# A change to a kernel

A Trainium2 kernel in raw Bass. Each change is traced through the code before it is run; then its result is given, and at the end why.

## The inputs

From the reference program:

~~~python
D_MODEL = 1024
BATCH = 1
SEQ = 512
DEPTH = 1
CHUNK = 64
N_MEM = 256
EPS = 1e-6
A_HEADS = 16
A_KV_HEADS = 2
A_HEAD_DIM = 64
A_GROUP = A_HEADS // A_KV_HEADS
WINDOW = 128
WIN_CHUNKS = WINDOW // CHUNK
KEY_SPAN = WIN_CHUNKS * CHUNK
REL_BUCKETS = 32
REL_MAX_DIST = WINDOW
X_HEADS = 4
X_HEAD_DIM = 128
POOL_WINDOWS = (2, 4, 8, 16)
POOL_GROUPS = len(POOL_WINDOWS)
POOL_GROUP_DIM = 128
POOL_WIDTH = POOL_GROUPS * POOL_GROUP_DIM
N_BRANCH = 3
D_FF = -(-8 * D_MODEL // 768) * 256
A_Q = A_HEADS * A_HEAD_DIM
A_KV = A_KV_HEADS * A_HEAD_DIM
X_Q = X_HEADS * X_HEAD_DIM
IN_COLS = A_Q + 2 * A_KV + X_Q + POOL_WIDTH + N_BRANCH * D_MODEL
kernel_name = "hybrid_swa_sink_pool_memxattn_block"
_drawn_inputs = setup_inputs
def setup_inputs(seed: int = 0) -> dict:
    key = jax.random.key(seed)
    ks = jax.random.split(key, 24)
    f32 = jnp.float32
    def nrm(k, shape, fan_in):
        return jax.random.normal(k, shape, f32) * (fan_in ** -0.5)
    def gain(k, shape):
        return jnp.ones(shape, f32) + 0.02 * jax.random.normal(k, shape, f32)
    L = DEPTH
    return {
        "x": jax.random.normal(ks[0], (BATCH, SEQ, D_MODEL), f32),
        "mem": jax.random.normal(ks[1], (BATCH, N_MEM, D_MODEL), f32),
        "norm_mix_pre": gain(ks[2], (L, D_MODEL)),
        "norm_mix_post": gain(ks[3], (L, D_MODEL)),
        "norm_mem": gain(ks[4], (L, D_MODEL)),
        "w_in": nrm(ks[5], (L, D_MODEL, IN_COLS), D_MODEL),
        "rel_bias": 0.1 * jax.random.normal(ks[6], (REL_BUCKETS, A_HEADS), f32),
        "attn_sinks": 0.5 * jax.random.normal(ks[7], (L, A_HEADS), f32),
        "w_mem_kv": nrm(ks[8], (L, D_MODEL, 2 * X_Q), D_MODEL),
        "w_pool_map": nrm(ks[9], (L, POOL_GROUPS, POOL_GROUP_DIM, POOL_GROUP_DIM), POOL_GROUP_DIM),
        "pool_scale": gain(ks[10], (L, POOL_WIDTH)),
        "w_branch_a": nrm(ks[11], (L, A_Q, D_MODEL), A_Q),
        "w_branch_x": nrm(ks[12], (L, X_Q, D_MODEL), X_Q),
        "w_branch_p": nrm(ks[13], (L, POOL_WIDTH, D_MODEL), POOL_WIDTH),
        "w_out": nrm(ks[14], (L, D_MODEL, D_MODEL), D_MODEL),
        "norm_ffn_pre": gain(ks[15], (L, D_MODEL)),
        "norm_ffn_post": gain(ks[16], (L, D_MODEL)),
        "w_ffn_gate": nrm(ks[17], (L, D_MODEL, D_FF), D_MODEL),
        "w_ffn_up": nrm(ks[18], (L, D_MODEL, D_FF), D_MODEL),
        "w_ffn_down": nrm(ks[19], (L, D_FF, D_MODEL), D_FF),
    }
def setup_inputs(seed=0):
    import zlib
    import numpy as np
    out = dict(_drawn_inputs(seed))
    spreads = {}
    factors = {'norm_mix_pre': 3.073,
     'norm_mix_post': 3.653,
     'norm_mem': 8.0,
     'rel_bias': 14.997,
     'attn_sinks': 64.0,
     'pool_scale': 9.841,
     'norm_ffn_pre': 3.447,
     'norm_ffn_post': 51.976}
    for name, (base, spread) in spreads.items():
        noise = np.random.default_rng([zlib.crc32(name.encode()), seed]).standard_normal(out[name].shape)
        drawn = base * np.exp(spread * noise) if base else spread * noise
        out[name] = __import__('jax').numpy.asarray(drawn.astype(out[name].dtype))
    for name, factor in factors.items():
        out[name] = (out[name] * factor).astype(out[name].dtype)
    return out
~~~

## The kernel

This version passes the check below. Parts that the changes do not touch are left out, as marked.

~~~python
import math
from contextlib import ExitStack
import numpy as np
import concourse.bass as bass
from concourse import mybir
F32 = mybir.dt.float32
F32R = mybir.dt.float32r
BF16 = mybir.dt.bfloat16
ALU = mybir.AluOpType
ACT = mybir.ActivationFunctionType
AX_X = mybir.AxisListType.X
P = 128
SEQ, D, N_MEM = 512, 1024, 256
TT, MT, KT = SEQ // P, N_MEM // P, D // P
CHUNK = 64
NC_ = SEQ // CHUNK
A_HEADS, HD, GROUPS = 16, 64, 2
KEYS = 2 * CHUNK
X_HEADS = 4
POOL_WINDOWS = (2, 4, 8, 16)
PAD = 16
# ... lines 22 to 31 left out
GATE_COL = PIN_COL + 4 * P
A_UNITS = GROUPS * NC_ // 2
# ... lines 34 to 37 left out
BLOCK_K = 4
# ... lines 39 to 41 left out
OPS = 7
# ... lines 43 to 48 left out
X_SCALE = 10
# ... lines 50 to 56 stand in the diff
    exact = nb // 2
# ... lines 58 to 61 left out
def products():
    return [("P1", "A11", "B11", "A"), ("P2", "A12", "B21", "B"), ("P6", "S2", "T2", "A"), ("P5", "S1", "T1", "C"),
            ("P7", "S3", "T3", "A"), ("P4", "A22", "T4", "D"), ("P3", "S4", "B22", "C")]
# ... lines 65 to 67 left out
def plan():
    steps = [[("mem", k)] for k in range(KT)]
# ... lines 70 to 72 left out
    steps += [[("pin", g)] for g in range(4)]
    def halves(kind, j):
# ... lines 75 to 90 stand in the diff
def encoder_block(nc, x, x_t, mem_t, g_mix_pre, g_mix_post, g_mem, w_in, rel_bias, sinks, w_mem_kv, w_pool_map,
                  pool_scale, w_branch_a, w_branch_x, w_branch_p, w_out, g_ffn_pre, g_ffn_post,
                  w_gate, w_up, w_down, out):
    steps, stream = plan()
    NS = len(steps)
    tiles = [t for s in steps for t in s]
    tile_no = {t: n for n, t in enumerate(tiles)}
# ... lines 98 to 104 stand in the diff
        if t[0] != "mem":
            d = copied_no if t[0] in copied_kinds else merged_no
            d[t] = len(d) + 1
    def ap(t, offset, pattern):
        return bass.AP(t.tensor, t.offset + offset, pattern)
# ... lines 110 to 112 left out
    def sb(name, kb, shape, dt=F32):
        return nc.alloc_sbuf_tensor_at(name, shape, dt, offset=BASE + int(kb * KB))
# ... lines 115 to 120 left out
    gates = sb("gates", 72, [P, 12, SEQ])
# ... lines 122 to 129 left out
    mrg_hi, mrg_lo = sb("mrg_hi", 96, [P, KT, SEQ], F32R), sb("mrg_lo", 112, [P, KT, SEQ], F32R)
    oa_hi, oa_lo = sb("oa_hi", 128, [P, 8, SEQ], F32R), sb("oa_lo", 144, [P, 8, SEQ], F32R)
# ... lines 132 to 139 left out
    ox_hi, ox_lo = sb("ox_hi", 160, [P, 4, SEQ], F32R), sb("ox_lo", 168, [P, 4, SEQ], F32R)
    op_hi, op_lo = sb("op_hi", 176, [P, 4, SEQ], F32R), sb("op_lo", 184, [P, 4, SEQ], F32R)
# ... lines 142 to 147 left out
    part = sb("part", 200, [P, SEQ])
    late_gates = sb("late_gates", 160, [P, 8, SEQ])
    late_op = [[sb(f"late_op{i}_{m}", narrow_at[(A0 + i) % 3] + 4 * n, [P, 4, 2 * P], F32R)[:, :, :]
# ... lines 151 to 153 left out
    late_kept = {"U1": sb("late_U1", 204, [P, 2, 2 * P]), "U2": sb("late_U2", 200, [P, 2, 2 * P])}
    late_kept["U3"] = late_kept["U1"]
# ... lines 156 to 164 stand in the diff
    for i, b in enumerate(("B11", "B21", "B12", "B22")):
        h2[b] = [sb(f"{b}_{part}", 148 + 8 * i + 4 * m, [P, 4, 2 * P], F32R) for m, part in enumerate(("hi", "lo"))]
    for i, b in enumerate(("T1", "T2", "T3", "T4")):
        h2[b] = [sb(f"{b}_{part}", 40 + 8 * i + 4 * m, [P, 4, 2 * P], F32R) for m, part in enumerate(("hi", "lo"))]
# ... lines 169 to 171 left out
    plain = {b: sb(f"{b}_f32", 112 + 4 * i, [P, 4, 2 * P]) for i, b in enumerate(("B11", "B21", "B12", "B22"))}
    plain |= {b: sb(f"{b}_f32", 96 + 4 * i, [P, 4, 2 * P]) for i, b in enumerate(("T1", "T2", "T3", "T4"))}
    sums = [sb("sum_odd", 180, [P, 4, 2 * P]), sb("sum_even", 184, [P, 4, 2 * P])]
    op_at = [72, 76, 80, 16, 20, 24, 28]
    op_slot = [[sb(f"op{i}_{part}", a, [P, 4, 2 * P], F32R) for a, part in zip(at, ("hi", "lo"))]
               for i, at in enumerate(((72, 76), (80, 192), (16, 20), (24, 28)))]
    up_out, gate_out = sb("up_out", 32, [P, 2, SEQ]), sb("gate_out", 36, [P, 2, SEQ])
    kept = {u: sb(u, 196 + 2 * n, [P, 2, 2 * P]) for n, u in enumerate(("U1", "U2", "U3"))}
    y_post = [sb(f"y_post{i}", 32 + 4 * i, [P, D]) for i in range(2)]
    w_block = {b: sb(b, a, [P, BLOCK_K, 512]) for b, a in (("W11", 148), ("W21", 156), ("W22", 172), ("W12", 180))}
    s_sum = {b: sb(b, a, [P, BLOCK_K, 2 * P]) for b, a in (("S1", 188), ("S2", 164), ("S4", 168))}
# ... lines 183 to 216 left out
    denom = small("denom", [P, 8])
# ... lines 218 to 223 stand in the diff
    with ExitStack() as ctx:
# ... lines 225 to 232 left out
        for n, t in enumerate(tiles):
# ... lines 234 to 236 left out
            step = next(i for i, end in enumerate(step_end) if n < end)
# ... lines 238 to 245 stand in the diff
        def mem_bank(m, h):
            return bk(2 * m + h)
        def sem(name):
            return ctx.enter_context(nc.semaphore(name))
# ... lines 250 to 253 left out
        row_in = [sem(f"row_in{k}") for k in range(KT)]
# ... lines 255 to 261 stand in the diff
        consts_ready, pads_ready, warmed = sem("consts_ready"), sem("pads_ready"), sem("warmed")
# ... lines 263 to 270 left out
        tile_full, tile_copied, tile_merged = sem("tile_full"), sem("tile_copied"), sem("tile_merged")
        masked = sem("masked")
        scores_full, scores_read, neg_max_ready, exps_done = (sem(n) for n in ("scores_full", "scores_read", "neg_max_ready", "exps_done"))
# ... lines 274 to 280 stand in the diff
        plain_ready, t_hi_done, t_split = sem("plain_ready"), sem("t_hi_done"), sem("t_split")
        block_in = {b: sem(f"{b}_in") for b in ("A11", "A12", "A21", "A22")}
        sums_ready = sem("sums_ready")
        late_in = {b: sem(f"late_{b}_in") for b in ("A11", "A12", "A21", "A22")}
        late_sums, late_hi, late_split, late_done = (sem(n) for n in ("late_sums", "late_hi", "late_split", "late_done"))
# ... lines 286 to 291 stand in the diff
        s_made, t_made, blocks_hi, blocks_split, rows_done = (sem(n) for n in ("s_made", "t_made", "blocks_hi", "blocks_split", "rows_done"))
# ... lines 293 to 297 left out
        wa_v = w_branch_a.rearrange("(k p) n -> p k n", p=P)
        wp_v, wx_v = (w.rearrange("(k p) n -> p k n", p=P) for w in (w_branch_p, w_branch_x))
        def chunk_halves(first):
# ... lines 301 to 304 left out
            if kind == "ffn":
                v, col = (up_v, gate_v)[n // 2], 0
            else:
                t, i = steps[n][0]
                if t in "px":
                    v = wp_v if t == "p" else wx_v
# ... lines 311 to 319 stand in the diff
            return [v[:, 4 * h:4 * h + 4, col:col + 2 * P] for h in range(2)]
# ... lines 321 to 338 left out
        def wait_split_free(eng, s):
            kind, n = stream[s]
            if kind == "step" and A0 <= n < A0 + 3:
# ... lines 342 to 354 stand in the diff
                i = n - K0
                if i == 0:
                    eng.wait_ge(blocks_out, 4 * PAIRS)
                elif i == 3:
                    eng.wait_ge(down_used, 1)
# ... lines 360 to 380 left out
        def split_hi(eng, s):
            if s < KT:
                eng.wait_ge(row_in[s], 16)
            elif s % 2 == 0:
                eng.wait_ge(raw_in[s // 2 % 2], raw_count(s // 2))
            wait_split_free(eng, s)
            hi, src = split_at(s)[0], raw_view(s)
            if s < HALVED:
                eng.activation(hi[:, 0:4, :], src[:, 0:4, :], ACT.Copy).then_inc(half_hi[s], 1)
                eng.activation(hi[:, 4:8, :], src[:, 4:8, :], ACT.Copy).then_inc(weights_hi, 1)
            else:
                eng.activation(hi, src, ACT.Copy).then_inc(weights_hi, 1)
        def split_lo(eng, s):
            hi, lo = split_at(s)
            if s < HALVED:
                eng.wait_ge(half_hi[s], 1)
                eng.tensor_tensor(lo[:, 0:4, :], raw_view(s)[:, 0:4, :], hi[:, 0:4, :].bitcast(F32), ALU.subtract)\
                   .then_inc(half_split[s], 1)
                eng.wait_ge(weights_hi, s + 1)
                eng.tensor_tensor(lo[:, 4:8, :], raw_view(s)[:, 4:8, :], hi[:, 4:8, :].bitcast(F32), ALU.subtract)\
                   .then_inc(weights_split, 1)
                return
            eng.wait_ge(weights_hi, s + 1)
            eng.tensor_tensor(lo, raw_view(s), hi.bitcast(F32), ALU.subtract).then_inc(weights_split, 1)
# ... lines 405 to 428 left out
        ROW_MOVES, SCALE_BANK = 38, 6
# ... lines 430 to 448 left out
        def mix_slot(j):
            return gates[:, j if j < 4 else 4 + j, :]
# ... lines 451 to 466 left out
        def late_token(name, hi):
            if name[0] == "T":
# ... lines 469 to 474 stand in the diff
            return f[:, bass.ds(2 * j, 2), :]
        def h2_at(t, h, hi):
# ... lines 477 to 479 left out
        def _(sp):
# ... lines 481 to 488 left out
            def load_chunk(c):
                sp.wait_ge(weights_split, 2 if c == 4 else 2 * c - 2)
                for h in range(2):
                    load_half(c, h, raw_in[c % 2])
# ... lines 493 to 550 left out
            for g in range(len(LATE)):
# ... lines 552 to 559 left out
                else:
                    sp.wait_ge(late_split, late_number(g - 1, 4))
                load_late("A21", g)
                if g > 0:
                    sp.wait_ge(late_split, late_number(g - 1, 5))
                load_late("A22", g)
# ... lines 566 to 576 stand in the diff
                load_chunk(c)
# ... lines 578 to 630 left out
        def _(pool):
# ... lines 632 to 644 left out
            def link(ins):
                chain[0] += 1
                ins.then_inc(pool_chain, 1)
                pool.wait_ge(pool_chain, chain[0])
# ... lines 649 to 668 left out
            pool.wait_ge(rows_turned, E_V - KT)
# ... lines 670 to 675 stand in the diff
                if g == 0:
                    pool.wait_ge(neg_max_ready, (steps.index([("pin", 0)]) - UNIT0) // 2 + 2)
                if g >= 1:
                    pool.wait_ge(tile_full, tile_no[("map", g - 1)] + 1)
# ... lines 680 to 684 left out
                diff = pooled[2 + n % 2]
# ... lines 686 to 691 stand in the diff
                link(pool.tensor_tensor(late_t[dst][0][:, :, :], late_token(name, True).bitcast(F32),
                                        late_token(name, False).bitcast(F32), ALU.add))
# ... lines 694 to 700 left out
            token_diff("T2", "T2", "T1")
# ... lines 702 to 707 stand in the diff
            pool.wait_ge(rows_turned, E_V - KT + 2 * TT)
# ... lines 709 to 724 left out
        def _(act):
# ... lines 726 to 762 left out
            def take(t):
                kind, i = t
                n = tile_no[t]
                src = bk(bank_of[n])
                act.wait_ge(tile_full, n + 1)
                if kind == "map":
                    act.activation(op_hi[:, i, :], src, ACT.Copy, scale=scale_p[:, i:i + 1]).then_inc(map_hi_done, 1)
            def sigmoids(i):
# ... lines 771 to 779 stand in the diff
                    act.wait_ge(late_in[name], 16 * g + 16)
# ... lines 781 to 786 left out
                    act.wait_ge(tile_full, tile_no[("gate", EARLY_GATES - 1)] + 1)
# ... lines 788 to 851 left out
            done = 2
            for s in range(NS):
                if unit_at(s - 2, 0) is not None:
                    o_hi(unit_at(s - 2, 0))
                if s == A0:
# ... lines 857 to 864 stand in the diff
                if s == KT:
# ... lines 866 to 901 left out
                if s == A0 - 3:
                    token_hi("T3")
# ... lines 904 to 911 stand in the diff
                    act.activation(h2_at(t, h, True), as4(row_bank(t, h)), ACT.Copy)\
                        .then_inc(turned_hi, 1)
            def plain_copy(t, signal=plain_ready):
                act.wait_ge(out_full, TT)
# ... lines 916 to 1095 left out
        def _(dve):
            chain = [0]
            def link(ins):
                chain[0] += 1
                ins.then_inc(vec_chain, 1)
                dve.wait_ge(vec_chain, chain[0])
# ... lines 1102 to 1200 left out
            def map_lo(g):
                dve.wait_ge(map_hi_done, g + 1)
                dve.scalar_tensor_tensor(out=op_lo[:, g, :], in0=bk(bank_of[tile_no[("map", g)]]), scalar=scale_p[:, g:g + 1],
                                         in1=op_hi[:, g, :].bitcast(F32), op0=ALU.mult, op1=ALU.subtract)\
                   .then_inc(tile_merged, 1)
            def merge(t):
# ... lines 1207 to 1231 stand in the diff
                dve.tensor_tensor(lo, late_block(products()[m][1]), hi.bitcast(F32), ALU.subtract).then_inc(late_split, 1)
# ... lines 1233 to 1337 left out
            for s in range(NS):
# ... lines 1339 to 1343 left out
                if s == A0:
# ... lines 1345 to 1352 stand in the diff
                    normalise(unit_at(s, 1))
# ... lines 1354 to 1378 left out
                if s >= 1 and not A0 - 6 < s <= A0:
                    for t in steps[s - 1]:
                        if t in copied_no and t[0] not in ("k", "v"):
# ... lines 1382 to 1388 stand in the diff
                if s == A0 - 2:
# ... lines 1390 to 1398 left out
                if s == MEM_TURNS + 1:
                    for e in range(E_X, E_V):
                        dve.wait_ge(rows_turned, e + 1 - KT)
                        if e < E_MV:
                            m = e - E_X
                            ins = dve.tensor_copy(mk[:, :, P * m:P * m + P], as4(bk(4 + e % 4)))
# ... lines 1405 to 1414 stand in the diff
                                  g_post_b[:, 512 * h:512 * h + 512], ALU.mult).then_inc(rows_gained, 1)
# ... lines 1416 to 1429 left out
# ... lines 1430 to 1436 stand in the diff
                    gained(t, h, NORM_MIX + 2 * t, 2 * t + h + 1)
                dve.wait_ge(rstd_ready, NORM_MIX + 2 * t + 1)
                add_rows(t, NORM_MIX + 2 * t, 0, D).then_inc(x1_ready, 1)
# ... lines 1440 to 1650 left out
        def _(pe):
            def three(dst, whi, wlo, xhi, xlo, first, last, swap=False, onto=False):
                pairs = [(whi, xhi), (whi, xlo), (wlo, xhi)]
                if swap:
                    pairs = [(xhi, whi), (xhi, wlo), (xlo, whi)]
                for n, (a, b) in enumerate(pairs):
                    ins = pe.matmul(dst, a, b, start=first and n == 0, stop=last and n == 2,
                                    skip_group_check=onto)
                return ins
# ... lines 1660 to 1663 left out
            def tile(t, s, midway=None):
# ... lines 1665 to 1669 left out
                elif bank_before[n] is not None:
                    before = tiles[bank_before[n]]
                    if before in copied_no:
                        pe.wait_ge(tile_copied, copied_no[before])
                    else:
# ... lines 1675 to 1681 stand in the diff
                    pe.matmul(dst, w_map[:, i, :], diff_at(i)[:, PAD:], start=True, stop=True).then_inc(tile_full, 1)
                    return
                if kind == "mem_sum":
# ... lines 1685 to 1687 left out
                    ins.then_inc(tile_full, 1)
# ... lines 1689 to 1700 stand in the diff
                    pe.wait_ge(o_split, UNITS)
                at = 4 * steps[s].index(t) if kind in "px" else 0
# ... lines 1703 to 1800 left out
            def late_product(g, m):
# ... lines 1802 to 1821 left out
                fresh = name not in ("P6", "P7", "P3")
                for i in range(2):
                    for k in range(4):
# ... lines 1825 to 1830 stand in the diff
            pe.wait_ge(consts_ready, PAD + 2)
# ... lines 1832 to 1869 left out
            def turn_h2(t):
# ... lines 1871 to 1884 stand in the diff
                                    k == 0, k == KT - 1, swap=True)
# ... lines 1886 to 1888 left out
            def ffn_part(e, half):
                for k in range(KT):
                    xhi, xlo = h2[f"B{k // 4 + 1}{half + 1}"]
# ... lines 1892 to 2025 left out
def kernel(**inputs):
# ... lines 2027 to 2030 left out
    for name in _INS:
# ... lines 2032 to 2040 left out
        elif name in ("norm_mem", "norm_mix_pre"):
# ... lines 2042 to 2047 left out
        for key, a in forms.items():
            arrays[key] = a = np.ascontiguousarray(a)
            args.append(nc.dram_tensor(key, a.shape, mybir.dt.from_np(a.dtype), kind="ExternalInput").ap())
# ... lines 2051 to 2054 left out
~~~

## The check

Each version is built for the chip and then run in the instruction-level simulator with its race detector on. The run must end, and the outputs must be finite and agree with the reference within bounds. A version can fail by a data race, a semaphore race, a deadlock, NaN or inf, wrong values, a read of memory that it has not written, or a refusal by the build. The simulator fills memory that was never written with NaN and refuses most reads of bytes that still belong to an earlier tile. The race detector takes semaphore waits and drains, with what follows from them, as order. Queue order serves between TensorE's matmuls and transposes, except in the row-tile case below; on another engine it does not order a compute instruction's write after an earlier compute instruction's read, whatever the distance. It also counts as data races, when nothing orders them, two engines on one PSUM bank and 32-partition quadrant, reads included; two matmuls from different row tiles of one tiling mode into one bank and quadrant; and two Pool instructions in which different Q7 cores both read or both write the same 16 partitions, the cores being counted from each operand's start partition. A wait on an engine's compute instruction covers its earlier compute instructions. Most reads of SBUF or PSUM bytes last written under another tensor's name are refused, padding included.

## Change 1, to the kernel above

~~~diff
--- before.py
+++ after.py
@@ -50,7 +50,10 @@
 MEM_SUM = 9
 MEM_TURNS = 12
 EARLY_GATES = 12
-LATE = (("a", 0), ("a", 4), ("p", 4))
+LATE = (("p", 4), ("a", 0), ("a", 4))
+BRANCH = (0, 4)
+TOKEN_SUMS = ("T1", "T3", "T2", "T4")
+TOKEN_SPLITS = ("T1", "T2", "T3", "T4")
 def bucket_ranges():
     rel = np.arange(-(KEYS - 1), CHUNK)[::-1]
     nb, n = REL_BUCKETS // 2, np.abs(rel)
@@ -75,16 +78,14 @@
         return [[(kind, j + i), (kind, j + i + 2)] for i in range(2)]
     steps += [[("gate", i)] for i in range(EARLY_GATES)]
     steps += halves("p", 0) + halves("x", 0) + halves("x", 4)
-    steps += [[("a", j)] for j in range(4)] + halves("p", 4) + [[("a", j)] for j in range(4, KT)]
+    steps += halves("p", 4)
     steps[MEM_SUM].append(("mem_sum", 0))
     first = steps.index([("pin", 0)])
     for g in range(4):
         steps[first + 3 + 2 * g].append(("map", g))
     n = len(steps)
     stream = [("step", s) for s in range(n)]
-    for c, at in ((1, n - 2), (0, n - 6)):
-        stream[at:at] = [("out", 2 * c), ("out", 2 * c + 1)]
-    stream += [("out", k) for k in range(4, KT)]
+    stream += [("out", k) for k in range(KT)]
     stream += [("ffn", e) for e in range(4)]
     stream += [("down", k) for k in range(K0, FT)]
     return steps, stream
@@ -98,7 +99,7 @@
     step_end = np.cumsum([len(s) for s in steps]).tolist()
     at_stream = {g: n for n, g in enumerate(stream)}
     UNIT0 = steps.index([("q", 5)])
-    A0 = steps.index([("a", 0)])
+    A0 = steps.index([("p", 4), ("p", 6)])
     copied_kinds = ("k", "v", "q", "qx", "pin", "gate")
     copied_no, merged_no = {}, {}
     for t in tiles:
@@ -156,9 +157,18 @@
     late_t = {b: (sb(f"late_{b}", lo, [P, 4, 2 * P]), sb(f"late_{b}_hi", hi, [P, 4, 2 * P], F32R),
                   sb(f"late_{b}_lo", lo, [P, 4, 2 * P], F32R))
               for b, lo, hi in (("T1", 100, 108), ("T2", 104, 124), ("T3", 96, 112), ("T4", 120, 116))}
-    out_at = [40, 48, 56, 64, 72, 80, 88, 196]
-    wo_hi = [sb(f"wo_hi{k}", a, [P, D], F32R) for k, a in enumerate(out_at)]
-    wo_lo = [sb(f"wo_lo{k}", a + 4, [P, D], F32R) for k, a in enumerate(out_at)]
+    br_op = late_op[2:3] + late_op[0:2]
+    br_op.append([sb(f"br_op3_{m}", 176 + 4 * n, [P, 4, 2 * P], F32R)[:, :, :] for n, m in enumerate(("hi", "lo"))])
+    br_raw = [sb(f"br_raw{i}", a, [P, 4, 2 * P]) for i, a in enumerate((192, 196, 184, 188))]
+    br_t = {b: (sb(f"br_{b}", whole, [P, 4, 2 * P]), sb(f"br_{b}_hi", lo + 8, [P, 4, 2 * P], F32R),
+                sb(f"br_{b}_lo", lo, [P, 4, 2 * P], F32R))
+            for b, whole, lo in (("T2", 108, 40), ("T1", 124, 44), ("T3", 104, 56), ("T4", 100, 60))}
+    br_kept = {"U1": sb("br_U1", 204, [P, 2, 2 * P]), "U2": sb("br_U2", 202, [P, 2, 2 * P])}
+    br_kept["U3"] = br_kept["U1"]
+    br_out = {"C11": br_kept["U1"], "C22": sb("br_C22", 200, [P, 2, 2 * P]), "C21": br_kept["U3"], "C12": br_kept["U2"]}
+    out_at = [(80, 84), (72, 76), (40, 48), (44, 52), (56, 64), (60, 68), (196, 200), (88, 92)]
+    wo_hi = [sb(f"wo_hi{k}", a, [P, D], F32R) for k, (a, _) in enumerate(out_at)]
+    wo_lo = [sb(f"wo_lo{k}", a, [P, D], F32R) for k, (_, a) in enumerate(out_at)]
     x1 = sb("x1", 128, [P, TT, D])
     g_post_b = sb("g_post_b", 144, [P, D])
     h2 = {}
@@ -218,6 +228,7 @@
     inv_denom = small("inv_denom", [P, 8])
     assert small_at[0] <= 207.8
     rel_dram = nc.dram_tensor("rel_scratch", [A_HEADS, 192], F32, kind="Internal").ap()
+    br_sum = {s: nc.dram_tensor(f"br_{s}", [D // 2, 4 * P], F32, kind="Internal").ap() for s in ("S1", "S2", "S3", "S4")}
     NORM_X, NORM_MIX, NORM_POST, NORM_MEM = 0, TT, 3 * TT, 4 * TT
     norm_parts = [1] * NORM_MIX + [2, 1] * TT + [2] * TT
     norm_part = [sum(norm_parts[:n]) for n in range(len(norm_parts))]
@@ -238,8 +249,8 @@
             free = 3 if UNIT0 - 2 <= step <= UNIT0 + 2 * UNITS + 1 else 4
             last = {b: m for m, b in enumerate(bank_of)}
             b = OUTER_BANK[t[0]] if t[0] in OUTER_BANK else min(range(free), key=lambda i: last.get(i, -1))
-            if A0 <= step < A0 + 4:
-                b = (step - A0 + 2) % 4
+            if step >= A0:
+                b = (n - step_end[A0 - 1] + 2) % 4
             bank_of.append(b)
             bank_before[n] = last.get(b)
         first_in_o_bank = min(n for n, b in enumerate(bank_of) if b == O_BANK and n >= step_end[UNIT0])
@@ -255,7 +266,6 @@
         x_loaded = [sem(f"x_loaded{i}") for i in range(TT)]
         xT_loaded = [sem(f"xT_loaded{i}") for i in range(4)]
         x_diag_ready, x_scaled, x_row_ready = (sem(n) for n in ("x_diag_ready", "x_scaled", "x_row_ready"))
-        x_again = [sem(f"x_again{i}") for i in range(TT)]
         gain_loaded = {n: sem(f"gain_{n}") for n in ("mem", "pre", "post", "ffn_pre", "ffn_post")}
         rel_loaded, rel_built, rel_saved, bias_loaded = (sem(n) for n in ("rel_loaded", "rel_built", "rel_saved", "bias_loaded"))
         smalls_loaded = sem("smalls_loaded")
@@ -274,7 +284,7 @@
         probs_ready, probs_turned, probsT_ready = (sem(n) for n in ("probs_ready", "probs_turned", "probsT_ready"))
         o_full, o_hi_done, o_split = sem("o_full"), sem("o_hi_done"), sem("o_split")
         pool_diff_ready, map_hi_done = sem("pool_diff_ready"), sem("map_hi_done")
-        sigmoid_ready, mixed_ready, mrg_hi_done, mrg_split = (sem(n) for n in ("sigmoid_ready", "mixed_ready", "mrg_hi_done", "mrg_split"))
+        sigmoid_ready, mrg_hi_done, mrg_split = (sem(n) for n in ("sigmoid_ready", "mrg_hi_done", "mrg_split"))
         out_full, rows_gained, x1_ready = sem("out_full"), sem("rows_gained"), sem("x1_ready")
         ffn_full, silu_ready, f_ready, f_hi_done, f_split = (sem(n) for n in ("ffn_full", "silu_ready", "f_ready", "f_hi_done", "f_split"))
         plain_saved = sem("plain_saved")
@@ -286,6 +296,9 @@
         late_t_made, late_t_hi, late_t_split = (sem(n) for n in ("late_t_made", "late_t_hi", "late_t_split"))
         late_kept_ready, late_blocks, late_scaled = (sem(n) for n in ("late_kept_ready", "late_blocks", "late_scaled"))
         late_sigmoid = sem("late_sigmoid")
+        br_copied, br_added = sem("br_copied"), sem("br_added")
+        br_hi, br_split, br_done = sem("br_hi"), sem("br_split"), sem("br_done")
+        br_kept_ready, br_blocks, br_mixed = sem("br_kept_ready"), sem("br_blocks"), sem("br_mixed")
         ops_hi, ops_split, product_done = sem("ops_hi"), sem("ops_split"), sem("product_done")
         kept_ready, blocks_out, silu_done = sem("kept_ready"), sem("blocks_out"), sem("silu_done")
         block_loaded = {b: sem(f"{b}_loaded") for b in ("W11", "W21", "W12", "W22")}
@@ -311,9 +324,7 @@
                     return [v[:, :, P * (i + 2 * h):P * (i + 2 * h) + 2 * P] for h in range(2)]
                 if t == "mem":
                     return [w_mem_kv[P * (i + h):P * (i + h + 1), :] for h in range(2)]
-                if t == "a":
-                    v, col = wa_v, P * i
-                elif t == "gate":
+                if t == "gate":
                     v, col = w_in_v, GATE_COL + (2 * D + P * i if i < 4 else D + P * (i - 4))
                 else:
                     v, col = w_in_v, {"k": K_COL, "q": 0, "qx": QX_COL, "pin": PIN_COL}[t] + P * i
@@ -342,13 +353,19 @@
                 eng.wait_ge(late_done, OPS * len(LATE) - 2 + n - A0)
             elif kind == "step" and n >= 3:
                 eng.wait_ge(tile_full, step_end[n - 3])
-            elif kind == "out" and n < 4:
-                eng.wait_ge(late_done, OPS * len(LATE))
+            elif kind == "out" and n == 0:
+                eng.wait_ge(tile_merged, merged_no[tiles[-1]])
+            elif kind == "out" and n == 1:
+                eng.wait_ge(mrg_split, 4)
+            elif kind == "out" and n < 6:
+                eng.wait_ge(br_done, OPS + n + 1)
+            elif kind == "out" and n == 6:
+                eng.wait_ge(br_mixed, 8)
+                eng.wait_ge(br_split, 2 * OPS)
             elif kind == "out":
-                eng.wait_ge(tile_full, len(tiles))
-                eng.wait_ge(mrg_split, KT)
+                eng.wait_ge(mrg_split, 8)
             elif kind == "ffn" and n < 3:
-                eng.wait_ge(tile_full, len(tiles))
+                eng.wait_ge(br_done, 2 * OPS)
             elif kind == "ffn" and n == 3:
                 eng.wait_ge(out_full, TT)
             elif kind == "down":
@@ -469,6 +486,17 @@
                 return late_t[name][1 if hi else 2][:, :, :]
             k, t = 4 * (int(name[1]) - 1), 2 * P * (int(name[2]) - 1)
             return (hT_hi if hi else hT_lo)[:, k:k + 4, t:t + 2 * P]
+        block_ins = list(late_in.values())
+        def br_token(name, hi):
+            if name[0] == "T":
+                return br_t[name][1 if hi else 2][:, :, :]
+            k, t = 4 * (int(name[1]) - 1), 2 * P * (int(name[2]) - 1)
+            return (oa_hi if hi else oa_lo)[:, k:k + 4, t:t + 2 * P]
+        def br_part(v, b):
+            j, half = (BRANCH[b // 4] + 2 * (b % 4 in (1, 2)), b % 4 in (1, 3))
+            if v is gates and j >= 4:
+                j += 4
+            return v[:, j:j + 2, 2 * P * half:2 * P * half + 2 * P]
         def both(name):
             return pair["CDAB".index(name)][:, :, 0:2 * P]
         def f_pair(j):
@@ -566,11 +594,33 @@
             sp.wait_ge(late_sums, 4 * len(LATE))
             load_chunk(late_chunk)
             sp.wait_ge(late_split, late_number(len(LATE) - 1, 5))
-            for c in range(late_chunk + 1, last_out + 1):
+            load_chunk(late_chunk + 1)
+            def load_branch(n):
+                g, m = divmod(n, OPS)
+                name = products()[m][1]
+                if n < 2:
+                    sp.wait_ge(late_split, OPS * len(LATE))
+                elif n < 4:
+                    sp.wait_ge(tile_full, len(tiles))
+                else:
+                    sp.wait_ge(br_split, n - 3)
+                if name[0] == "S":
+                    sp.wait_ge(br_added, 64)
+                    src = br_sum[name].rearrange("(k p) n -> p k n", p=P)[:, :, 2 * P * g:2 * P * g + 2 * P]
+                else:
+                    k, col = 4 * (int(name[2]) - 1), P * BRANCH[g] + 2 * P * (int(name[1]) - 1)
+                    src = wa_v[:, k:k + 4, col:col + 2 * P]
+                sp.dma_start(br_raw[n % 4][:, :, :], src).then_inc(block_ins[n % 4], 16)
+            load_branch(0)
+            load_branch(1)
+            load_chunk(late_chunk + 2)
+            for n in range(2, 2 * OPS):
+                load_branch(n)
+            for c in range(late_chunk + 3, last_out + 1):
                 load_chunk(c)
-            sp.wait_ge(tile_full, len(tiles))
+            sp.wait_ge(br_done, 2 * OPS)
             for t in range(TT):
-                sp.dma_start(x1[:, t, :], x[P * t:P * t + P, :]).then_inc(x_again[t], 16)
+                sp.dma_start(x1[:, t, :], x[P * t:P * t + P, :]).then_inc(x_loaded[t], 16)
             sp.dma_start(g_post_b[:, :], row_bcast(g_mix_post)).then_inc(gain_loaded["post"], 16)
             sp.dma_start(g_ffn_pre_b[:, :], row_bcast(g_ffn_pre)).then_inc(gain_loaded["ffn_pre"], 16)
             for c in range(FFN0 // 2, FFN0 // 2 + 2):
@@ -670,6 +720,16 @@
             for i in range(4):
                 pool.memset(pooled[i][:, 0:PAD], 0.0).then_inc(pads_ready, 1)
             pool.wait_ge(pads_ready, 6)
+            def br_block(name):
+                k, r = D // 2 * (int(name[2]) - 1), int(name[1]) - 1
+                return w_branch_a[k:k + D // 2, :].rearrange("k (g r n) -> k g r n", g=2, r=2)[:, :, r, :]
+            def br_summed(name):
+                return br_sum[name].rearrange("k (g n) -> k g n", g=2)
+            for name, a in (("S1", "A21"), ("S3", "A11"), ("S2", "A11"), ("S4", "A12")):
+                pool.dma_start(br_summed(name), br_block(a)).then_inc(br_copied, 16)
+            pool.wait_ge(br_copied, 64)
+            for name, b in (("S1", "A22"), ("S3", "A21")):
+                pool.dma_start(br_summed(name), br_block(b), accum_op=ALU.add, max_dma_last_dim=4096).then_inc(br_added, 16)
             for g, w in enumerate(POOL_WINDOWS):
                 src = pooled[g % 2]
                 pool.wait_ge(tile_copied, copied_no[("pin", g)])
@@ -686,6 +746,9 @@
                 link(pool.tensor_scalar(diff[:, PAD:], cur[:, PAD:], 1.0 / w, 0.0, ALU.mult, ALU.add))
                 link(pool.tensor_tensor(diff[:, PAD:PAD + w - 1], cur[:, PAD:PAD + w - 1], inv_count[:, 0:w - 1], ALU.mult))
                 pool.tensor_tensor(diff[:, PAD:], diff[:, PAD:], src[:, PAD:], ALU.subtract).then_inc(pool_diff_ready, 1)
+            for name, b, before in (("S2", "S1", 32), ("S4", "S2", 48)):
+                pool.wait_ge(br_added, before)
+                pool.dma_start(br_summed(name), br_summed(b), accum_op=ALU.add, max_dma_last_dim=4096).then_inc(br_added, 16)
             pool.wait_ge(o_full, A_UNITS)
             pool.wait_ge(tile_full, tile_no[("map", 3)] + 1)
             def token_block(dst, name):
@@ -702,6 +765,29 @@
             token_block("T4", "B21")
             pool.tensor_tensor(late_t["T4"][0][:, :, :], late_t["T4"][0][:, :, :], late_t["T2"][0][:, :, :], ALU.subtract)\
                 .then_inc(late_t_made, 1)
+            def br_rebuilt(dst, name):
+                link(pool.tensor_tensor(br_t[dst][0][:, :, :], br_token(name, True).bitcast(F32),
+                                        br_token(name, False).bitcast(F32), ALU.add))
+            def br_token_sum(dst, a, b, op=ALU.subtract):
+                pool.tensor_tensor(br_t[dst][0][:, :, :], br_t[a][0][:, :, :], br_t[b][0][:, :, :], op)\
+                    .then_inc(late_t_made, 1)
+                pool.wait_ge(late_t_made, TOKEN_SUMS.index(dst) + 2)
+            pool.wait_ge(o_split, A_UNITS)
+            pool.wait_ge(late_done, OPS * len(LATE) - 3)
+            br_rebuilt("T3", "B12")
+            br_rebuilt("T1", "B11")
+            br_token_sum("T1", "T3", "T1")
+            br_rebuilt("T2", "B22")
+            br_token_sum("T3", "T2", "T3")
+            br_token_sum("T2", "T1", "T2")
+            br_rebuilt("T4", "B21")
+            br_token_sum("T4", "T4", "T2", ALU.add)
+            for b in range(4 * len(BRANCH)):
+                v = br_out[("C11", "C22", "C21", "C12")[b % 4]][:, :, :]
+                pool.wait_ge(br_blocks, b + 1)
+                pool.wait_ge(late_sigmoid, 2 * (b // 4) + 4)
+                link(pool.tensor_tensor(v, v, br_part(late_gates, b), ALU.mult))
+                pool.tensor_tensor(br_part(gates, b), br_part(gates, b), v, ALU.add).then_inc(br_mixed, 1)
             for n in range(NORM_MIX, NORM_POST):
                 inverse_rms(n)
             pool.wait_ge(out_full, TT)
@@ -771,9 +857,34 @@
                 act.wait_ge(tile_copied, copied_no[("gate", i + 1)])
                 v = gates[:, i:i + 2, :]
                 act.activation(v, v, ACT.Sigmoid).then_inc(sigmoid_ready, 1)
-            def merged_hi(j):
-                act.wait_ge(mixed_ready, j + 1)
-                act.activation(mrg_hi[:, j, :], mix_slot(j), ACT.Copy).then_inc(mrg_hi_done, 1)
+            def br_operand_hi(n):
+                act.wait_ge(block_ins[n % 4], 16 * (len(LATE) + n // 4) + 16)
+                if n == 0:
+                    act.wait_ge(late_done, OPS * len(LATE))
+                elif n < 3:
+                    act.wait_ge(tile_full, step_end[A0 + n - 1])
+                elif n > 3:
+                    act.wait_ge(br_done, n - 3)
+                act.activation(br_op[n % 4][0], br_raw[n % 4][:, :, :], ACT.Copy).then_inc(br_hi, 1)
+            def br_token_hi(b):
+                act.wait_ge(late_t_made, TOKEN_SUMS.index(b) + 2)
+                act.wait_ge(late_done, OPS * len(LATE))
+                act.activation(br_t[b][1][:, :, :], br_t[b][0][:, :, :], ACT.Copy, scale=-1.0 if b == "T1" else 1.0)\
+                   .then_inc(late_t_hi, 1)
+            def br_keep(g, u):
+                act.wait_ge(br_done, OPS * g + {"U1": 1, "U2": 3, "U3": 5}[u])
+                if u == "U3" or g:
+                    act.wait_ge(br_mixed, 4 * g + {"U1": -1, "U2": 0, "U3": 1}[u])
+                elif u == "U1":
+                    act.wait_ge(late_blocks, 4 * len(LATE))
+                else:
+                    act.wait_ge(late_scaled, 2 * len(LATE))
+                act.activation(br_kept[u][:, :, :], both("A"), ACT.Copy).then_inc(br_kept_ready, 1)
+            def merged_hi(b):
+                act.wait_ge(br_mixed, b + 1)
+                act.activation(br_part(mrg_hi, b), br_part(gates, b), ACT.Copy).then_inc(mrg_hi_done, 1)
+            def out_hi(k):
+                split_hi(act, at_stream[("out", k)])
             def late_operand_hi(g, m):
                 name = products()[m][1]
                 if name[0] == "A":
@@ -857,8 +968,6 @@
                     for g in range(len(LATE)):
                         late_group(g)
                     done += 2
-                if s >= 2 and steps[s - 2][0][0] == "a":
-                    merged_hi(steps[s - 2][0][1])
                 if s == A0 + 1:
                     late_sigmoids(len(LATE) - 1, "gate")
                     late_sigmoids(len(LATE) - 1, "up")
@@ -904,8 +1013,47 @@
                     token_hi("T4")
                 if s in (A0 - 2, A0 - 1):
                     late_operand_hi(0, s - A0 + 2)
-            for j in (KT - 2, KT - 1):
-                merged_hi(j)
+            br_operand_hi(0)
+            br_token_hi("T1")
+            br_operand_hi(1)
+            br_token_hi("T2")
+            br_operand_hi(2)
+            br_operand_hi(3)
+            br_token_hi("T3")
+            out_hi(0)
+            br_keep(0, "U1")
+            br_operand_hi(4)
+            br_token_hi("T4")
+            br_operand_hi(5)
+            br_keep(0, "U2")
+            br_operand_hi(6)
+            merged_hi(0)
+            br_operand_hi(7)
+            br_keep(0, "U3")
+            br_operand_hi(8)
+            br_operand_hi(9)
+            merged_hi(1)
+            br_operand_hi(10)
+            merged_hi(2)
+            br_keep(1, "U1")
+            br_operand_hi(11)
+            merged_hi(3)
+            br_operand_hi(12)
+            out_hi(1)
+            br_keep(1, "U2")
+            br_operand_hi(13)
+            merged_hi(4)
+            out_hi(2)
+            out_hi(3)
+            br_keep(1, "U3")
+            out_hi(4)
+            out_hi(5)
+            merged_hi(5)
+            merged_hi(6)
+            out_hi(6)
+            merged_hi(7)
+            out_hi(7)
+            done += KT
             def h2_hi(t):
                 for h in range(2):
                     act.wait_ge(rows_turned, E_V - KT + 2 * t + h + 1)
@@ -1207,25 +1355,49 @@
                 kind, j = t
                 n = tile_no[t]
                 dve.wait_ge(tile_full, n + 1)
-                if kind == "a" or (kind == "p" and j >= 4):
-                    dve.wait_ge(late_sigmoid, 2 * [k for k, at in LATE].index(kind) + (2 * (j // 4) + 2 if kind == "a" else 2))
+                if kind == "p" and j >= 4:
+                    dve.wait_ge(late_sigmoid, 2)
                 else:
                     dve.wait_ge(sigmoid_ready, (j if kind == "p" else 4 + j) // 2 + 1)
-                onto = kind == "a" or (kind == "p") == (j >= 4)
+                onto = (kind == "p") == (j >= 4)
                 dst = part[:, :] if onto else gate_slot(kind, j)
                 dve.tensor_tensor(dst, bk(bank_of[n]), gate_slot(kind, j), ALU.mult).then_inc(tile_merged, 1)
                 if onto:
                     dve.wait_ge(tile_merged, merged_no[t])
-                    ins = dve.tensor_tensor(mix_slot(j), mix_slot(j), part[:, :], ALU.add)
-                    if kind == "a":
-                        ins.then_inc(mixed_ready, 1)
-                        dve.wait_ge(mixed_ready, j + 1)
-                    else:
-                        link(ins)
-            def merged_lo(j):
-                dve.wait_ge(mrg_hi_done, j + 1)
-                dve.tensor_tensor(mrg_lo[:, j, :], mix_slot(j), mrg_hi[:, j, :].bitcast(F32), ALU.subtract)\
+                    link(dve.tensor_tensor(mix_slot(j), mix_slot(j), part[:, :], ALU.add))
+            def merged_lo(b):
+                dve.wait_ge(mrg_hi_done, b + 1)
+                dve.tensor_tensor(br_part(mrg_lo, b), br_part(gates, b), br_part(mrg_hi, b).bitcast(F32), ALU.subtract)\
                    .then_inc(mrg_split, 1)
+            def br_operand_lo(n):
+                hi, lo = br_op[n % 4]
+                dve.wait_ge(br_hi, n + 1)
+                dve.tensor_tensor(lo, br_raw[n % 4][:, :, :], hi.bitcast(F32), ALU.subtract).then_inc(br_split, 1)
+            def br_token_lo(b):
+                dve.wait_ge(late_t_hi, TOKEN_SPLITS.index(b) + 5)
+                whole, hi, lo = (v[:, :, :] for v in br_t[b])
+                if b == "T1":
+                    ins = dve.scalar_tensor_tensor(out=lo, in0=whole, scalar=-1.0, in1=hi.bitcast(F32), op0=ALU.mult,
+                                                   op1=ALU.subtract)
+                else:
+                    ins = dve.tensor_tensor(lo, whole, hi.bitcast(F32), ALU.subtract)
+                ins.then_inc(late_t_split, 1)
+            def br_block_out(g, c):
+                dve.wait_ge(br_done, OPS * g + {"C11": 2, "C22": 5, "C21": 6, "C12": 7}[c])
+                dve.wait_ge(br_kept_ready, 3 * g + {"C11": 1, "C22": 3, "C21": 3, "C12": 2}[c])
+                out = br_out[c][:, :, :]
+                if c == "C22":
+                    if g:
+                        dve.wait_ge(br_mixed, 4 * g - 2)
+                    ins = dve.scalar_tensor_tensor(out=out, in0=both("C"), scalar=-1.0, in1=br_kept["U3"][:, :, :],
+                                                   op0=ALU.mult, op1=ALU.subtract)
+                elif c == "C21":
+                    ins = dve.tensor_tensor(out, both("D"), out, ALU.subtract)
+                else:
+                    ins = dve.tensor_tensor(out, both("B" if c == "C11" else "C"), out, ALU.add)
+                ins.then_inc(br_blocks, 1)
+            def out_lo(k):
+                split_lo(dve, at_stream[("out", k)])
             def late_operand_lo(g, m):
                 hi, lo = late_op[m % 4]
                 dve.wait_ge(late_hi, late_number(g, m))
@@ -1345,8 +1517,6 @@
                     for g in range(len(LATE)):
                         late_group(g)
                     done += 2
-                if s >= 2 and steps[s - 2][0][0] == "a":
-                    merged_lo(steps[s - 2][0][1])
                 if unit_at(s, 0) is not None:
                     maxima(unit_at(s, 0))
                 if unit_at(s, 1) is not None:
@@ -1382,7 +1552,7 @@
                             scaled_take(t)
                         if t[0] == "map":
                             map_lo(t[1])
-                        elif t[0] in "axp":
+                        elif t[0] in "xp":
                             merge(t)
                         elif t in merged_no:
                             mem_evicted(t)
@@ -1405,10 +1575,52 @@
                         else:
                             ins = dve.tensor_copy(v_c[:, 4 * (e - E_MV):4 * (e - E_MV) + 4, :], as4(bk(4 + e % 4)))
                         ins.then_inc(turned_split, 1)
+                if s == A0:
+                    br_operand_lo(0)
+                    br_token_lo("T1")
+            br_operand_lo(1)
             for t in steps[NS - 1]:
                 merge(t)
-            for j in (KT - 2, KT - 1):
-                merged_lo(j)
+            br_token_lo("T2")
+            br_operand_lo(2)
+            br_operand_lo(3)
+            br_token_lo("T3")
+            out_lo(0)
+            br_operand_lo(4)
+            br_token_lo("T4")
+            br_block_out(0, "C11")
+            br_operand_lo(5)
+            br_operand_lo(6)
+            merged_lo(0)
+            br_operand_lo(7)
+            br_block_out(0, "C22")
+            br_operand_lo(8)
+            br_block_out(0, "C21")
+            br_operand_lo(9)
+            merged_lo(1)
+            br_block_out(0, "C12")
+            br_operand_lo(10)
+            merged_lo(2)
+            br_operand_lo(11)
+            merged_lo(3)
+            br_block_out(1, "C11")
+            br_operand_lo(12)
+            out_lo(1)
+            br_operand_lo(13)
+            merged_lo(4)
+            out_lo(2)
+            out_lo(3)
+            br_block_out(1, "C22")
+            out_lo(4)
+            br_block_out(1, "C21")
+            out_lo(5)
+            merged_lo(5)
+            br_block_out(1, "C12")
+            merged_lo(6)
+            out_lo(6)
+            merged_lo(7)
+            out_lo(7)
+            done += KT
             def gained(t, h, n, number, y=y):
                 dve.wait_ge(squares_summed, norm_part[n] + h + 1)
                 dve.tensor_tensor(y[t % 2][:, 512 * h:512 * h + 512], row_bank(t, h),
@@ -1430,7 +1642,7 @@
             for t in range(TT):
                 if t >= 1:
                     h2_lo(t - 1)
-                dve.wait_ge(x_again[t], 16)
+                dve.wait_ge(x_loaded[t], 32)
                 if t >= 2:
                     dve.wait_ge(rows_turned, E_V - KT + 2 * t - 2)
                 for h in range(2):
@@ -1675,7 +1887,7 @@
                         pe.wait_ge(tile_merged, merged_no[before])
                 elif bank_of[n] <= O_BANK:
                     pe.wait_ge(mem_rows_out, bank_of[n] + 1)
-                if A0 <= s < A0 + 4:
+                if s >= A0:
                     pe.wait_ge(late_blocks, 4 * len(LATE) - (1 if bank_of[n] >= 2 else 0))
                 if kind == "map":
                     pe.wait_ge(pool_diff_ready, i + 1)
@@ -1689,12 +1901,10 @@
                     return
                 whi, wlo = w_hi[s % 3], w_lo[s % 3]
                 pe.wait_ge(weights_split, at_stream[("step", s)] + 1)
-                if kind in ("a", "p", "x"):
-                    xhi, xlo = {"a": (oa_hi, oa_lo), "p": (op_hi, op_lo), "x": (ox_hi, ox_lo)}[kind]
+                if kind in ("p", "x"):
+                    xhi, xlo = {"p": (op_hi, op_lo), "x": (ox_hi, ox_lo)}[kind]
                 else:
                     xhi, xlo = hT_hi, hT_lo
-                if kind == "a":
-                    pe.wait_ge(o_split, A_UNITS)
                 if kind == "p":
                     pe.wait_ge(tile_merged, merged_no[("map", 3)])
                 if kind == "x":
@@ -1825,6 +2035,38 @@
                         ins = three(both(bank)[:, i, :], whi[:, k, P * i:P * i + P], wlo[:, k, P * i:P * i + P],
                                     xhi[:, k, :], xlo[:, k, :], fresh and k == 0, k == 3, onto=not fresh)
                 ins.then_inc(late_done, 1)
+            def branch_product(n):
+                g, m = divmod(n, OPS)
+                name, a, b, bank = products()[m]
+                pe.wait_ge(br_split, n + 1)
+                if name == "P1":
+                    if g:
+                        pe.wait_ge(br_kept_ready, 3 * g)
+                    else:
+                        pe.wait_ge(late_kept_ready, 3 * len(LATE))
+                        pe.wait_ge(o_split, A_UNITS)
+                if name == "P2" and g:
+                    pe.wait_ge(br_blocks, 4 * g - 3)
+                if name == "P5":
+                    if g:
+                        pe.wait_ge(br_blocks, 4 * g)
+                    else:
+                        pe.wait_ge(tile_merged, merged_no[tiles[-1]])
+                if name == "P6":
+                    pe.wait_ge(br_kept_ready, 3 * g + 1)
+                if name == "P7":
+                    pe.wait_ge(br_kept_ready, 3 * g + 2)
+                if name == "P3":
+                    pe.wait_ge(br_blocks, 4 * g + 2)
+                if g == 0 and b[0] == "T":
+                    pe.wait_ge(late_t_split, TOKEN_SPLITS.index(b) + 5)
+                (whi, wlo), xhi, xlo = br_op[n % 4], br_token(b, True), br_token(b, False)
+                fresh = name not in ("P6", "P7", "P3")
+                for i in range(2):
+                    for k in range(4):
+                        ins = three(both(bank)[:, i, :], whi[:, k, P * i:P * i + P], wlo[:, k, P * i:P * i + P],
+                                    xhi[:, k, :], xlo[:, k, :], fresh and k == 0, k == 3, onto=not fresh)
+                ins.then_inc(br_done, 1)
             def warm_up(n, bank):
                 for _ in range(n):
                     pe.transpose(bk(bank)[:, 0:P], ident[:, :], ident[:, :])
@@ -1871,14 +2113,18 @@
                 pe.wait_ge(rows_normed, t + 1)
                 for h in range(2):
                     turn_to(row_bank(t, h), y[t % 2][:, 512 * h:512 * h + 512])
-            pe.wait_ge(late_kept_ready, 3 * len(LATE))
+            for n in range(OPS * len(BRANCH)):
+                branch_product(n)
+            pe.wait_ge(br_kept_ready, 3 * len(BRANCH))
             for t in range(TT):
                 if t == 1:
-                    pe.wait_ge(tile_merged, merged_no[tiles[-1]])
+                    pe.wait_ge(br_blocks, 4 * len(BRANCH))
+                if t == 2:
+                    pe.wait_ge(mrg_split, 4 * len(BRANCH))
                 for k in range(KT):
                     if t == 0:
                         pe.wait_ge(weights_split, at_stream[("out", k)] + 1)
-                        pe.wait_ge(mrg_split, k + 1)
+                        pe.wait_ge(mrg_split, 4 * (k // 4) + (1 if k % 4 < 2 else 3))
                     for h in range(2):
                         ins = three(row_bank(t, h), wo_hi[k][:, 512 * h:512 * h + 512], wo_lo[k][:, 512 * h:512 * h + 512],
                                     mrg_hi[:, k, P * t:P * t + P], mrg_lo[:, k, P * t:P * t + P],
~~~

### Trace

1. The diff, in order.
- `LATE` becomes p4, a0, a4. `BRANCH`, `TOKEN_SUMS` and `TOKEN_SPLITS` are new.
- `plan` drops the eight "a" steps and puts all eight "out" entries after the steps. A0 is now the first p4 step, and NS = A0+2.
- New SBUF names: `br_op`, `br_raw`, `br_t`, `br_kept`, `br_out`. `wo_hi`/`wo_lo` move. New DRAM: `br_sum`.
- Banks for steps from A0: 2, 3, 0, 1.
- Semaphores: `x_again` and `mixed_ready` go; the `br_*` family comes.
- SP: `load_branch` for 14 blocks. Pool: DRAM sums, token sums, gate mixing.
- ACT, DVE, PE: 14 products in two groups, and merged halves in eight blocks instead of rows.

2. Is the algebra right with sums only? S1=A21+A22, S3=A11+A21, S2=A11+S1, S4=A12+S2. Tokens as used: T1=B11-B12 (scale -1), T3=B22-B12, T2=B12-B11-B22, T4=B21+T2.
U3 = P1+P6+P7 = -A21·B11 + A22·T2. C21 = P4-U3 = A21·B11+A22·B21. C22 = -P5-U3 = A21·B12+A22·B22. C12 = P5+P3+U2 = A11·B12+A12·B22. All four blocks are correct.

3. DRAM sums. Four copies bring `br_copied` to 64, which is waited. S1 and S3 accumulate, and `pool.wait_ge(br_added, 32)` needs both. S2 then reads S1; S4 waits 48, so S2 has landed. SP waits 64 before any S load. Columns agree: `(g r n)` gives 512g+256r, and the direct load gives 128·BRANCH[g]+256(r-1). The DMA order is closed by full semaphore counts.

4. Loads. `br_raw` 2 and 3 (184, 188) lie on `op_lo`. Load 2 waits `tile_full` for all tiles, so every p matmul has read it. Load n≥4 waits `br_split` n-3, meaning block n-4 has been consumed. The `block_ins` count 16·(3+n//4)+16 continues after three late groups.

5. Operand slots. `br_op[0]` is late_op2, free at `late_done` 21. `br_op[1]` and `br_op[2]` are the weight slots of steps A0 and A0+1, awaited by `step_end[A0+n-1]`. `br_op[3]` (176, 180) lies on `op_hi`; its raw block came after the full tile wait. Later reuse waits `br_done` n-3. These are ordered.

6. Token buffers. Pool writes 104, 124, 108 and 100 over late T2 lo, T2 hi, T1 hi and T1 lo after `late_done` 18, which covers P6 and P5 of the last late group. The hi/lo forms at 40–72 wait for 21. Does `mrg_hi` at 100 (b=1) overwrite T4's whole form too early? `merged_hi(1)` waits `br_mixed` 2, hence `br_blocks` 2, hence DVE past `br_token_lo("T4")`. Safe.

7. Output weights. wo0 (80, 84) covers gates slots 4–7 and waits the last merge. wo1 (72, 76) covers mix slots 0–3 and waits `mrg_split` 4. wo2 to wo5 wait `br_done` 10, 11, 12, 13, the last uses of T2, T1, T3, T4. wo6 waits `br_mixed` 8 and `br_split` 14. wo7 waits `mrg_split` 8. All match.

8. PSUM. P1 of group 1 waits three keeps (A), P2 waits C11 of group 0 (B), P5 waits four blocks (C), and P5 of group 0 waits the last merge. P6 and P7 wait the keep before adding on, and P3 waits C22. Output rows wait `br_kept_ready` 6, then `br_blocks` 8, then `mrg_split` 8. For t=0, k=0 waits b=0 and k=2 waits b=2; token half 0 is exactly those blocks.

9. Is there a cycle? First trips: DVE at s=A0 waits `br_hi` 1, and ACT gets there because both p4 splits were counted by `done += 2` in the late part. Middle: ACT `merged_hi(1)` needs C22, which DVE issues before lo(8); ACT's hi(8) needs `br_done` 5 and load 8. Last: ACT `out_hi(6)` needs C12 of group 1, whose predecessor `merged_lo(5)` follows ACT's earlier `merged_hi(5)`. No cycle appears in the printed lines. The late bodies and `late_chunk` are not printed.

10. Shared result buffers. `br_kept["U3"] = br_kept["U1"]`, and `br_out["C21"]` is that same buffer at 204. Keep U3 waits `br_mixed` 1, so C11 has been consumed. Group 1's U1 waits 3, U2 waits 4 and U3 waits 5; its C22 waits `br_mixed` 2. Reuse across engines is closed.

11. Reuse on DVE itself. C22 reads `in1=br_kept["U3"][:, :, :]`. Then C21 executes `dve.tensor_tensor(out, both("D"), out, ALU.subtract)` and writes that buffer. This is a write after an earlier read on DVE, which queue order does not cover in this check. Which wait proves C22 finished?
C21 of group 0 waits `br_done` 6 and `br_kept_ready` 3. `br_done` 6 is P4, whose waits are `br_split` 6 and the T4 split, both from DVE instructions before C22. Only P3, the seventh, waits `br_blocks` 2.

12. Can the instruction between them close it? Group 0 issues C22, `br_operand_lo(8)`, C21. lo(8) waits `br_hi` 9. ACT's hi(8) waits `br_done` 5 and load 8; load 8 waits `br_split` 5. ACT before that had keep U3 (`br_done` 5, `br_mixed` 1) and hi(7) (`br_done` 4). None comes from C22 or a later DVE instruction.
Group 1: `out_lo(4)` stands between. `out_hi(4)` waits `br_done` 12, and C21 waits 13, again P4 and not P3. Its raw chunk waits earlier splits. The pair is open in both groups.

13. Is this how other same-engine reuse is handled? Pool waits `late_t_made` after each token sum, and `merge` links its read of `part` before the next write. In-place C11 and C12 are single instructions with no earlier DVE reader of their buffers left open. Only the C22/C21 pair lacks a wait.

14. Weighing: algebra, DRAM sums, banks and wait counts hold as far as printed. The unordered C22 read and C21 write of the buffer at 204 do not depend on the schedule, since no chain of waits joins them. The forecast is a data race reported at C21 of the first branch group. What remains uncertain lies in the unprinted late code.

Verdict before the run: it fails with a data race (chance of passing: 24 in 100).

### Result

The version passed the check. It also gave the right result on a Trainium2 chip.

## Why change 1 passed

A near version failed with a data race:

~~~text
RaceCondition: Single-core race (core 0)
WRITE(br_T1_lo_133) without proper synchronization with prior op READ(br_T1_131) which is Pool instruction #116, but this WRITE is only synchronized with Pool instructions through #113.
Prior Instruction I-707 :  PL TensorTensor wait:S[late_t_made]>=3 out=[dt.float32@br_T2_128_set:[[1024, 128], [1, 1024]]] in=[dt.float32@br_T1_131_set:[[1024, 128], [1, 1024]], dt.float32@br_T2_128_set:[[1024, 128], [1, 1024]]] op=AluOpType.subtract  update:S[late_t_made]++1
[cut]
~~~

From that version to this one:

~~~diff
--- before.py
+++ after.py
@@ -161,7 +161,7 @@
     br_op.append([sb(f"br_op3_{m}", 176 + 4 * n, [P, 4, 2 * P], F32R)[:, :, :] for n, m in enumerate(("hi", "lo"))])
     br_raw = [sb(f"br_raw{i}", a, [P, 4, 2 * P]) for i, a in enumerate((192, 196, 184, 188))]
-    br_t = {b: (sb(f"br_{b}", lo, [P, 4, 2 * P]), sb(f"br_{b}_hi", lo + 8, [P, 4, 2 * P], F32R),
+    br_t = {b: (sb(f"br_{b}", whole, [P, 4, 2 * P]), sb(f"br_{b}_hi", lo + 8, [P, 4, 2 * P], F32R),
                 sb(f"br_{b}_lo", lo, [P, 4, 2 * P], F32R))
-            for b, lo in (("T2", 40), ("T1", 44), ("T3", 56), ("T4", 60))}
+            for b, whole, lo in (("T2", 108, 40), ("T1", 124, 44), ("T3", 104, 56), ("T4", 100, 60))}
     br_kept = {"U1": sb("br_U1", 204, [P, 2, 2 * P]), "U2": sb("br_U2", 202, [P, 2, 2 * P])}
     br_kept["U3"] = br_kept["U1"]
~~~

The place the near run shows to be fragile is the token sums. There `br_T1` and `br_T1_lo` shared one address, 44. ACT's `br_token_hi("T1")` waits `late_t_made` 2, and DVE's `br_token_lo("T1")` waits only the resulting `late_t_hi` 5. Pool still reads T1 in `br_token_sum("T2", "T1", "T2")`, which finishes at `late_t_made` 4.

The message fits: the write of `br_T1_lo` is ordered only through Pool #113 (likely the T1 sum), while #116 reads `br_T1` after its wait `late_t_made>=3`. T2 had the same shape with the T4 sum.

In this version `(("T2", 108, 40), ("T1", 124, 44), ("T3", 104, 56), ("T4", 100, 60))` gives each whole form its own 4 KiB, so the lo write touches nothing that Pool still reads. The new homes are free: `late_done` 18 covers P6 and P5 of the last late group, which read late T2 and T1. They are next overwritten by merged blocks, behind `br_mixed`.

The rule comes from the message: a write must be ordered after another engine's read. The pass settles that no race was reported; the chip's result was also right.

The trace in hindsight. The forecast was wrong. Step 11 went wrong. It took C22's read of `br_kept["U3"]`, then C21's in-place write on DVE, as certain to be reported. The recount agrees that no printed semaphore chain joins the pair, and this pass shows only that it was not reported. Why the detector accepts it is not shown; that C21 itself reads the buffer it writes may matter, which is not run.

For the chip, the Trainium skill's PSUM page calls the VectorE queue strict FIFO. One instruction stands between the two, `br_operand_lo(8)` or `out_lo(4)`, so a late read by C22 is unlikely; the page gives no explicit rule for a write after a read. Step 13's "Only the C22/C21 pair lacks a wait" was not established for unrelated code, and step 14's forecast fell with step 11.

Step 6 checked who owned 104, 124, 108 and 100 before, but never asked why whole and lo forms are apart. `TOKEN_SUMS` shows it: T1 is made first and read again third.

To carry over. Where a split form could share bytes with its source, list every later reader of the source on other engines and check that the split's wait covers the last of them, not just the instruction that made the source.
